# A change to a kernel

A Trainium2 kernel in raw Bass. Each change is traced through the code before it is run; then its result is given, and at the end why.

## The inputs

From the reference program:

~~~python
D_MODEL = 1024
BATCH = 1
SEQ = 256
DEPTH = 2
N_MIXERS = 4
Q_BLOCK = 128
GATHER_CHUNK = 16
MAX_POS_OFFSET = 4096
MLA_HEADS = 8
MLA_NOPE = 128
MLA_ROPE = 64
MLA_V = 128
MLA_Q_RANK = 256
MLA_KV_RANK = 256
ROPE_BASE = 10000.0
MOBA_HEADS = 8
MOBA_HD = 128
MOBA_BLOCK = 256
MOBA_TOPK = 3
NSA_HEADS = 8
NSA_GROUPS = 2
NSA_HD = 128
NSA_CMP_LEN = 32
NSA_CMP_STRIDE = 16
NSA_SEL_BLOCK = 64
NSA_SEL_TOPN = 16
NSA_WINDOW = 512
NSA_FORCE_BONUS = 100.0
SB_HEADS = 8
SB_HD = 128
D_FF = 2816
CONV_W = 3
LN_EPS = 1e-5
RMS_EPS = 1e-6
NEG = -1e30
TINY = 1e-30
DEEPNORM_ALPHA = (2 * DEPTH) ** 0.25
DEEPNORM_BETA = (8 * DEPTH) ** -0.25
HEAD_DIM = 64
A_Q_HEADS = 8
A_KV_HEADS = 2
A_GROUP = A_Q_HEADS // A_KV_HEADS
WINDOW = 128
BLOCK = 128
B_HEADS = 8
A_WIDTH = A_Q_HEADS * HEAD_DIM
A_KV_WIDTH = A_KV_HEADS * HEAD_DIM
B_WIDTH = B_HEADS * HEAD_DIM
ATTN_WIDTH = A_WIDTH + B_WIDTH
ATTN_IN = sum(ATTN_SPLITS)
REL_BUCKETS = 32
REL_MAX_EXACT = 16
REL_MAX_DIST = 128
LRU_BLOCKS = 8
def setup_inputs(seed=0):
    out = dict(first_inputs(seed))
    for name, value in second_inputs(seed + 1).items():
        if name != "x":
            out[name + "_2"] = value
    return out
def setup_inputs(seed=0):
    import zlib
    import numpy as np
    out = dict(_drawn_inputs(seed))
    spreads = {}
    factors = {'ffn_conv_b': 8.0,
     'mla_q_norm': 8.0,
     'mla_kv_norm': 8.0,
     'rel_bias_2': 8.0,
     'norm_g_2': 7.186,
     'ada_b_2': 3.603,
     'attn_sinks_2': 64.0,
     'attn_b_f_2': 4.105,
     'lru_conv_b_2': 6.17,
     'lru_w_a_2': 3.219,
     'lru_b_a_2': 64.0,
     'lru_b_x_2': 33.728}
    for name, (base, spread) in spreads.items():
        noise = np.random.default_rng([zlib.crc32(name.encode()), seed]).standard_normal(out[name].shape)
        drawn = base * np.exp(spread * noise) if base else spread * noise
        out[name] = __import__('jax').numpy.asarray(drawn.astype(out[name].dtype))
    for name, factor in factors.items():
        out[name] = (out[name] * factor).astype(out[name].dtype)
    return out
~~~

## The kernel

This version passes the check below. Parts that the changes do not touch are left out, as marked.

~~~python
from contextlib import ExitStack
import numpy as np
import concourse.bass as bass
from concourse import mybir
P = 128
D = 1024
KT = D // P
S = 256
QB = S // P
DFF = 2816
FT = DFF // P
FI = FT // 2
# ... lines 13 to 88 left out
def weight_stream(w):
    out = []
    def cols(key, src, n0, n=256, copies=1):
        out.append((key, [(src[:, n0:n0 + n].rearrange("(k p) c -> p k c", p=P), i * n) for i in range(copies)],
                    n * copies))
    def rows2(name, src):
        for m in range(4):
            out.append(((name, m), [(src[m * 256:(m + 1) * 256, :].rearrange("(k p) c -> p k c", p=P), 0)], D))
    def ffn(i):
        for it in range(FI + 1):
# ... lines 99 to 170 left out
def build(nc, w, consts, out):
# ... lines 172 to 181 left out
    mods, first_half = modulation_stream(w)
    NG = 1 + max(g for g, _, _ in mods)
# ... lines 184 to 192 left out
    mod_sem = [f"mod_early{n}" if n in early else f"mod_early{n % 4 * 2 + 1}" if n in halved else f"mod_in{n % MODRAW}"
               for n in range(len(mods))]
    mod_place = [(n % 4 // 2, n % 2 * D) if n in halved else (n % MODRAW, 0) for n in range(len(mods))]
# ... lines 196 to 201 left out
    mod_landed = [sum(16 * len(mods[m][2]) for m in range(n + 1) if mod_sem[m] == mod_sem[n]) for n in range(len(mods))]
    with ExitStack() as ctx:
# ... lines 204 to 206 left out
        def sem(name):
            if name not in sems:
                sems[name] = ctx.enter_context(nc.semaphore(name))
            return sems[name]
# ... lines 211 to 218 left out
        x = sb("x", [P, QB * D])
        grow = sb("grow", [P, D])
# ... lines 221 to 269 left out
        mod_width = [D] + [max(sum(src.shape[1] for src, _ in parts) for h, _, parts in mods if h == g)
                           for g in range(1, NG)]
        mod_end = [1 + max(n for n, (h, _, _) in enumerate(mods) if h == g) for g in range(NG)]
        parts_before = [sum(mod_width[:g]) // (4 * P) for g in range(NG)]
        row_parts = {1: (0, 1), 3: (0, 1), 5: (0, 1), 6: (2, 3), 8: (0, 1), 10: (0, 1)}
        def xrows(t, h=None):
            return x[:, t * D:(t + 1) * D] if h is None else x[:, t * D + 512 * h:t * D + 512 * h + 512]
        def qrows(t, h):
            return qz[:, t * D + 512 * h:t * D + 512 * h + 512]
        gain_row = [bias[:, 4 * S:8 * S], bias[:, 4 * S:8 * S], vv[:, 0:D], of[:, 0:D]]
        offset_row = [vv[:, 0:D], kk[:, 8 * S:12 * S], vv[:, D:2 * D], of[:, D:2 * D]]
        final_row = kk[:, 8 * S:12 * S]
        f_log, f_abs, f_exp, f_half, f_term = (prob[:, 512 + 32 * i:544 + 32 * i] for i in range(5))
        not_later = prob[:, 6 * P:7 * P]
        f_wide = prob[:, 7 * P:9 * P]
        def by_token(ap):
            return ap.rearrange("p (t r) -> p t r", t=2)
        def query_quad(m):
            return (of, qz)[m][:, 4 * S:8 * S].rearrange("p (n o s) -> p n o s", n=2, o=2)
        def forget_query(h):
            return tiles((of, qz)[h // 4], 4 + h % 4, 5 + h % 4)
        half_rows = [slice(0, 64), slice(64, P)]
        def gained_rows(t, h):
            return kk[:, 1024 * t + 512 * h:1024 * t + 512 * h + 512]
        last_unit = [unit0("mla_o", 3) + 1, unit0("ffo", 0, FI - 1) + 1, unit0("moba_o", 3) + 1,
                     unit0("ffo", 1, FI - 1) + 1, unit0("attn_o", 3) + 1, unit0("lru_o", 3) + 1]
        gate_row = [w["mod_b"][0:1, 2 * D:3 * D], w["mod_b"][0:1, 5 * D:6 * D], w["mod_b"][1:2, 2 * D:3 * D],
                    w["mod_b"][1:2, 5 * D:6 * D], w["ada_b_2"][0:1, 2 * D:3 * D], w["ada_b_2"][1:2, 2 * D:3 * D]]
        N_SUM, N_SQ, N_PIVOT, N_MEAN, N_DIFF, N_ND, N_OFF, N_STD, N_R, N_NB = 0, 2, 4, 5, 6, 7, 8, 9, 10, 11
        N_DUMMY, N_EPS = 20, 21
        turn_index = {n: i for i, n in enumerate(sorted((0, 1, 2, 4, 5)))}
        def nst(t, a, n=1):
            return nstat[:, 24 * t + a:24 * t + a + n]
        HIGH_ACT, HIGH_DVE = (3, 5, 7), (0, 1, 2, 4, 6)
        norm_src = {0: "x", 1: "x", 2: "x", 4: "q", 5: "q"}
        norm_h = {0: 1, 1: 2, 2: 3, 4: 4, 5: 5}
        norm_projection = {0: 0, 1: 1, 2: 2, 4: 3, 5: 4}
        def stage(name, n):
            return sem(name + ("_rows" if n == 4 else ""))
        def order(n):
            return 0 if n == 4 else n - (n > 4)
        def h_slot(m):
            return bank[4 + m // 2][:, (m % 2) * S:(m % 2 + 1) * S]
        pcol = {}
        for b, rows in enumerate(PB):
            at = b * P
            for name, n in rows:
                pcol[name] = cols[:, at:at + n]
                at += n
        c_act = small[:, 0:16]
        lam8 = small[:, 16:24]
        posq = small[:, 24:26]
        def unit_ap(ring, u):
            return ring[:, (u % UNITS) * UL:(u % UNITS) * UL + unit_len[u]]
        w_hi_f, w_lo_f = w_hi[:, :, :].rearrange("p a b -> p (a b)"), w_lo[:, :, :].rearrange("p a b -> p (a b)")
        def hi(u):
            return unit_ap(w_hi_f, u)
        def lo(u):
            return unit_ap(w_lo_f, u)
        def raw_unit(u):
            at = (u % 2) * unit_len[u - 1]
            return raw[:, u // 2 % RAW, at:at + unit_len[u]]
        HEAD = {"mla": 0, "moba": 8, "swa": 16, "fgt": 24}
        SCALE = {"mla": (NOPE + ROPE) ** -0.5, "moba": 128 ** -0.5, "swa": HD2 ** -0.5, "fgt": HD2 ** -0.5}
        turn_keys = [("moba_in", i) for i in range(12)] + [("f", 0), ("a_kv", 0)]
        turn_keys += [(n, m) for n in ("a_q", "b_q", "b_k", "b_v") for m in range(2)]
        turn_keys += [(n, m) for n in ("a_gate", "xr", "l_gate") for m in range(4)]
        turn_banks = [0, 1, 2, 3, 0, 1, 2, 3, 7, 4, 5, 6] + [0, 1, 2, 3, 4, 5, 6, 7, 4, 5] + [6, 7, 4, 5]
        turn_banks += [0, 1, 2, 3, 0, 1, 2, 3]
        turn_of = {key: n for n, key in enumerate(turn_keys)}
        bank_of = {key: bank[b] for key, b in zip(turn_keys, turn_banks)}
        turn_before = {key: max([i + 1 for i in range(n) if turn_banks[i] == turn_banks[n]], default=0)
                       for n, key in enumerate(turn_keys)}
        split0 = unit0("mla_o", 0)
        beside_units = {
            "mla": {t: split0 + u - AHEAD for t, u in enumerate((0, 2, 2, 2, 3, 4, 5, 6, 7, 9), -1)},
            "moba": {t: unit0("moba_in", 9) + t for t in range(6)} | {t: unit0("moba_o", 0) + t - 6 for t in range(6, 10)},
            "swa": {t: unit0("b_q", 0) + t for t in range(10)},
            "fgt": {t: unit0("a_gate", 1) + t for t in range(6)} | {t: unit0("attn_o", 0) + t - 7 for t in (7, 8)},
        }
        gate_raw = [None, tiles(qz, 0, 2), tiles(qz, 2, 4), tiles(kk, 0, 2)]
# ... lines 351 to 355 left out
        def first_slot(k):
            return modraw[:, k // 2, k % 2 * D:k % 2 * D + D] if k < 4 else (vv, of)[k // 2 - 2][:, k % 2 * D:k % 2 * D + D]
        def early_slot(n):
            return bias[:, n * D:n * D + D] if n < 2 else first_slot(n - 2)
# ... lines 360 to 363 left out
        def _(sp):
# ... lines 365 to 392 left out
            for n in (0, 2, 4, 6):
                sp.wait_ge(sem("first_summed"), max(n - 1, 5))
                sp.dma_start(row_halves(early_slot(n)), mods[n][2][0][0]).then_inc(sem(f"mod_early{n}"), 16)
# ... lines 396 to 415 left out
            for n in range(RAW + 2, len(chunks)):
                free_chunk(n)
                weights(n)
            for t, h, made in ((0, 0, "out_dve"), (0, 1, "out_act"), (1, 0, "out_dve")):
                sp.wait_ge(sem(made), t + 1)
                sp.dma_start(out[0, t * P:(t + 1) * P, 512 * h:512 * h + 512], qrows(t, h)).then_inc(
                    sem("stored"), 16)
            sp.wait_ge(sem("stored"), 48)
            sp.wait_ge(sem("stored_last"), 16)
        N_PARAM = sum(len(rows) for rows in PB) - 2
        @block.gpsimd
        def _(pool):
            pool.memset(ones[:, :], 1.0).then_inc(sem("ones"), 1)
            def modulation(a, b):
                for n in range(a, b):
                    pool.wait_ge(sem("mod_summed"), freed_by(n))
                    half, base = mod_place[n]
                    for src, at in mods[n][2]:
                        pool.dma_start(modraw[:, half, base + at:base + at + src.shape[1]], src).then_inc(
                            sem(mod_sem[n]), 16)
            for k in (1, 3, 5, 7):
                if k == 3:
                    pool.dma_start(x[:, :].rearrange("p (t f) -> p t f", t=2),
                                   w["x"][0].rearrange("(t p) f -> p t f", p=P)).then_inc(sem("x_in"), 16)
                pool.dma_start(row_halves(first_slot(k)), first_half[k]).then_inc(sem(f"first_in{k}"), 16)
            pool.dma_start(relb[0:BUCKETS, :], w["rel_bias_2"]).then_inc(sem("relb_in"), 16)
            for n in (1, 3, 5, 7):
                pool.wait_ge(sem("first_summed"), min(n + 4, KT))
                pool.dma_start(row_halves(early_slot(n)), mods[n][2][0][0]).then_inc(sem(f"mod_early{n}"), 16)
            modulation(KT, KT + 2)
            pool.wait_ge(sem("bias_row"), 1)
            pool.dma_start(ebias, probT[0:8, 0:CAUSAL].rearrange("h (q j) -> h q j", q=1).broadcast_to(
                [8, SKEW, CAUSAL])).then_inc(sem("ebias_out"), 16)
            modulation(KT + 2, 4 * KT)
            pool.wait_ge(sem("dist_ready"), 2)
            def alibi_table(h):
                if h >= 2:
# ... lines 453 to 462 stand in the diff
            alibi_table(HEADS - 1)
            modulation(7 * KT - 2, 8 * KT)
            pool.wait_ge(sem("head_out"), 16)
            pool.wait_ge(sem("x_updated"), 3)
            pool.memset(vv[:, :], 0.0).then_inc(sem("vv_zero"), 1)
            pool.wait_ge(sem("ebias_out"), 16)
            pool.wait_ge(sem("alibi"), 8)
            pool.wait_ge(sem("q_rotated"), 2)
            for a in range(0, P, SKEW):
                src = bass.AP(ebias.tensor, P - 1 - a, [[CAUSAL - 1, SKEW], [SKEW * CAUSAL, 8], [1, S]])
# ... lines 473 to 479 stand in the diff
            def start_unit(u):
                pe.wait_ge(sem("w_hi_ready"), u + 1 - split0)
                pe.wait_ge(sem("w_lo_ready"), u + 1 - split0)
            def start_whole(u):
                pe.wait_ge(sem(f"w_in{u // 2 % RAW}_{u % 2}"), landed[u // 2])
            def feature_product(dst, u, cut, a_hi, a_lo, first, last):
                pe.matmul(dst, cut(hi(u)), a_hi, start=first, stop=False, skip_group_check=True)
                pe.matmul(dst, cut(hi(u)), a_lo, start=False, stop=False, skip_group_check=True)
                return pe.matmul(dst, cut(lo(u)), a_hi, start=False, stop=last, skip_group_check=True)
            def token_product(dst, u, cut, a_hi, a_lo, first, last):
                pe.matmul(dst, a_hi, cut(hi(u)), start=first, stop=False, skip_group_check=True)
                pe.matmul(dst, a_hi, cut(lo(u)), start=False, stop=False, skip_group_check=True)
                return pe.matmul(dst, a_lo, cut(hi(u)), start=False, stop=last, skip_group_check=True)
            def wait_high(i, m):
                if m in HIGH_ACT:
                    pe.wait_ge(sem("h_hi_act"), len(HIGH_ACT) * i + HIGH_ACT.index(m) + 1)
                else:
                    pe.wait_ge(sem("h_hi_dve"), len(HIGH_DVE) * i + HIGH_DVE.index(m) + 1)
            def rising_product(dst, u, k, kt, width, step, e):
                a_hi, a_lo = tiles(h_hi, kt, kt + 1), tiles(h_lo, kt, kt + 1)
                parts = range(width // step)
                for f in parts:
                    at = k * width + f * step
                    out = dst[0:step, f * S:(f + 1) * S]
                    pe.matmul(out, hi(u)[:, at:at + step], a_hi, start=kt == 0 and f == 0, stop=False,
                              skip_group_check=True)
                    pe.matmul(out, lo(u)[:, at:at + step], a_hi, start=False, stop=False, skip_group_check=True)
                pe.wait_ge(sem("h_ready"), 8 * e - 8 + kt + 1)
                for f in parts:
                    at = k * width + f * step
                    out = dst[0:step, f * S:(f + 1) * S]
                    ins = pe.matmul(out, hi(u)[:, at:at + step], a_lo, start=False, stop=kt == KT - 1,
                                    skip_group_check=True)
                return ins
            def columns_unit(key, i, dst, a, width=256, e=None):
                u = unit0(*key) + i
                step = min(width, P)
# ... lines 517 to 568 left out
                    ins.then_inc(sem("fold_turned"), 1)
                    fold_n[0] += 1
            def keep_busy(count):
                for _ in range(count):
                    pe.matmul(bank[0][:, 0:S], o_hi[:, 0:P], tiles(o_hi, 0, 1), start=True, stop=True,
                              skip_group_check=True)
            def norm_turns(n):
                src = x if norm_src[n] == "x" else qz
                i, p = turn_index[n], norm_projection[n]
                pe.wait_ge(sem("fold_summed"), fold_n[0])
                fillers = 5
                if n in (2, 4):
                    fold({2: 6, 4: 8}[n], (2, 3), {2: (2, 3), 4: (0, 1)}[n])
                    fillers = 0
                keep_busy(fillers)
                pe.wait_ge(sem("acc_read"), 4 * p + 3)
                keep_busy(fillers)
                pe.wait_ge(sem("acc_read"), 4 * p + 4)
                keep_busy(fillers)
                if n == 4:
                    pe.wait_ge(sem("x_full"), 1)
                    keep_busy(8)
                    pe.wait_ge(sem("x_full"), 3)
                    keep_busy(8)
                    pe.wait_ge(sem("x_full"), 4)
                    keep_busy(8)
                    for half in range(2):
                        for t in range(2):
                            if t:
                                pe.wait_ge(sem("xn_dve"), 2 * i + 1 + half)
                            else:
                                pe.wait_ge(sem("xn_act"), 2 * i + 1 + half)
                            for m in range(4 * half, 4 * half + 4):
                                ins = pe.transpose(h_slot(m)[:, t * P:(t + 1) * P],
                                                   src[:, t * D + m * P:t * D + (m + 1) * P], ident)
                                if t and m % 2:
                                    ins.then_inc(sem("xn_turned"), 1)
                    return
                for t in range(2):
                    if t:
                        pe.wait_ge(stage("offset_ready", n), 2 * order(n) + 2)
                        keep_busy(5)
                        pe.wait_ge(stage("rooted", n), 2 * order(n) + 2)
                        keep_busy(5)
                    for m in range(KT):
                        if m % 4 == 0:
                            if t:
                                pe.wait_ge(sem("xn_dve"), 2 * i + 1 + m // 4)
                            else:
                                pe.wait_ge(sem("xn_act"), 2 * i + 1 + m // 4)
                        if t == 0 and m % 2 == 0:
                            pe.wait_ge(sem("acc_read"), 4 * norm_projection[n] + m // 2 + 1)
                        ins = pe.transpose(h_slot(m)[:, t * P:(t + 1) * P], src[:, t * D + m * P:t * D + (m + 1) * P],
                                           ident)
                        if t and m % 2:
                            ins.then_inc(sem("xn_turned"), 1)
            def score(kind, scores, h):
                g = HEAD[kind] + h
                if h >= 2:
                    pe.wait_ge(sem("shifted"), g - 1)
                b = bank[h % 2]
                ops = scores(h)
                for i, (q, k) in enumerate(ops):
                    pe.matmul(b[:, 0:P], q[:, 0:P], k[:, 0:P], start=i == 0, stop=i == len(ops) - 1,
                              skip_group_check=True)
                for i, (q, k) in enumerate(ops):
                    ins = pe.matmul(b[:, P:CAUSAL], q[:, P:S], k[:, 0:S], start=False, stop=i == len(ops) - 1,
                                    skip_group_check=True)
                ins.then_inc(sem("scores"), 1)
            def attention(kind, scores, value, pair, beside):
                h0 = HEAD[kind]
                for t in range(HEADS + 2):
                    if t + 1 < HEADS:
                        score(kind, scores, t + 1)
                    if 1 <= t <= HEADS:
                        g = h0 + t - 1
                        pe.wait_ge(sem("prob_ready"), g + 1)
                        if t >= 2:
                            pe.wait_ge(sem("probT_ready"), g)
                        for i in range(3):
                            ins = pe.transpose(bank[2][:, i * P:(i + 1) * P],
# ... lines 650 to 741 left out
            for m in range(KT):
                for t in range(2):
                    at = (m % 2) * S + t * P
                    ins = pe.transpose(bank[4 + m // 2][:, at:at + P], x[:, t * D + m * P:t * D + (m + 1) * P],
# ... lines 746 to 1013 left out
            gates(1)
            pe.wait_ge(sem("turn_read"), turn_of[("xr", 3)] + 1)
            columns_chunk(("l_gate", 2), bank[l_gate_banks[2]], (h_hi, h_lo))
            columns_chunk(("l_gate", 3), bank[l_gate_banks[3]], (h_hi, h_lo))
            pe.wait_ge(sem("rg_read"), 16)
            pe.wait_ge(sem("turn_read"), turn_of[("l_gate", 1)] + 1)
            out_projection("lru_o", 10)
        @block.scalar
        def _(act):
            nxt = [split0]
            def ahead(u):
                while nxt[0] <= min(u, NU - 1):
                    v = nxt[0]
                    act.wait_ge(sem(f"w_in{v // 2 % RAW}_{v % 2}"), landed[v // 2])
                    if v >= split0 + UNITS:
                        act.wait_ge(sem("w_used"), v - UNITS + 1)
                    act.activation(hi(v), raw_unit(v), ACT.Copy).then_inc(sem("w_hi_ready"), 1)
                    nxt[0] += 1
            def product(*key):
                u = unit0(*key) + 1
                ahead(u + AHEAD)
                act.wait_ge(sem("w_used"), u + 1)
            def gate_bias(p):
                act.dma_start(grow[:, :], gate_row[p].broadcast_to([P, D])).then_inc(sem("grow_in"), 16)
            def ln_rows(n):
                act.dma_start(gain_row[n], w["ln_g"][n // 2, n % 2:n % 2 + 1, :].broadcast_to([P, D])).then_inc(
                    sem("rows_in"), 16)
                act.dma_start(offset_row[n], w["ln_b"][n // 2, n % 2:n % 2 + 1, :].broadcast_to([P, D])).then_inc(
                    sem("rows_in"), 16)
            def sqrt_table():
                act.activation(nst(0, N_DUMMY), ones[:, 0:1], ACT.Sqrt)
            def squares(n, t, h, centre=False):
                if centre:
                    ins = act.activation(qrows(t, h), xrows(t, h), ACT.Square, bias=nst(t, N_PIVOT),
                                         accum_out=nst(t, N_SQ + h))
                else:
                    ins = act.activation(qrows(t, h), xrows(t, h), ACT.Square, accum_out=nst(t, N_SQ + h))
                ins.then_inc(stage("squared", n), 1)
            def centred_squares(n, t, h):
                if h == 0:
                    act.wait_ge(sem("pivot"), 2 * n + t + 1)
                else:
                    act.wait_ge(sem("z_ready"), 4 * n + 2 * t + 2)
                squares(n, t, h, True)
            def root(n, t):
                act.wait_ge(stage("squared", n), 4 * order(n) + 2 * t + 2)
                act.wait_ge(stage("offset_ready", n), 2 * order(n) + t + 1)
                act.activation(nst(t, N_STD), nst(t, N_SQ + 1), ACT.Sqrt, bias=nst(t, N_OFF), scale=1.0 / D).then_inc(
                    stage("rooted", n), 1)
            def normed(n, t, h):
                act.wait_ge(stage("recip_ready", n), 2 * order(n) + t + 1)
                if norm_src[n] == "x":
                    ins = act.activation(xrows(t, h), xrows(t, h), ACT.Identity, bias=nst(t, N_NB), scale=nst(t, N_R))
                else:
                    ins = act.activation(qrows(t, h), xrows(t, h), ACT.Copy, scale=nst(t, N_R))
                ins.then_inc(sem("xn_act"), 1)
            def evict(n):
                e, i = norm_h[n], turn_index[n]
                def high(m):
                    act.wait_ge(sem("h_evicted"), 8 * i + m + 1)
                    act.activation(tiles(h_hi, m, m + 1), tiles(hf, m, m + 1), ACT.Copy).then_inc(
                        sem("h_hi_act"), 1)
                act.wait_ge(sem("coefs"), e + 1)
                for m in range(KT):
                    if m % 2 == 0:
                        act.wait_ge(sem("xn_turned"), 4 * i + m // 2 + 1)
                    act.activation(tiles(hf, m, m + 1), h_slot(m), ACT.Identity,
                                   bias=lncol[:, 16 * e + 8 + m:16 * e + 9 + m],
                                   scale=lncol[:, 16 * e + m:16 * e + m + 1]).then_inc(sem("h_evicted"), 1)
                    if m - 1 in HIGH_ACT:
                        high(m - 1)
                high(KT - 1)
            def layer_norm(n):
                centred_squares(n, 0, 0)
                centred_squares(n, 0, 1)
                root(n, 0)
                centred_squares(n, 1, 0)
                normed(n, 0, 0)
                normed(n, 0, 1)
                centred_squares(n, 1, 1)
                root(n, 1)
                evict(n)
            def rms_squares(n, p, t):
                for h in range(2):
                    act.wait_ge(sem("z_ready"), 4 * p + 2 * t + h + 1)
                    squares(n, t, h)
            def rms_norm(n, p):
# ... lines 1101 to 1203 left out
            act.activation(nst(1, N_DUMMY), ones[:, 0:1], ACT.Silu)
# ... lines 1205 to 1397 left out
            def first_taps(m):
# ... lines 1399 to 1405 left out
                if m == 1:
                    act.wait_ge(sem("h_ready"), 40)
                    act.dma_start(final_row, w["final_g_2"].rearrange("(o f) -> o f", o=1).broadcast_to(
                        [P, D])).then_inc(sem("final_in"), 16)
# ... lines 1410 to 1491 left out
            def out_rows(t, count):
                act.wait_ge(sem("gained"), count)
                act.wait_ge(stage("recip_ready", 6), 2 * order(6) + t + 1)
                act.activation(qrows(t, 1), gained_rows(t, 1), ACT.Copy, scale=nst(t, N_R)).then_inc(sem("out_act"), 1)
            rms_squares(6, 5, 0)
            root(6, 0)
            act.wait_ge(sem("z_ready"), 23)
            squares(6, 1, 0)
            out_rows(0, 2)
            act.wait_ge(sem("z_ready"), 24)
# ... lines 1502 to 1507 left out
        def _(dve):
# ... lines 1509 to 1515 left out
            def ahead(u):
                while nxt[0] <= min(u, NU - 1):
                    v = nxt[0]
                    dve.wait_ge(sem("w_hi_ready"), v + 1 - split0)
                    dve.tensor_tensor(lo(v), raw_unit(v), hi(v).bitcast(F32), ALU.subtract).then_inc(
# ... lines 1521 to 1530 left out
            def modulate(count):
                for n in range(mod_n[0], mod_n[0] + count):
                    g, k, _ = mods[n]
# ... lines 1534 to 1545 left out
                    else:
                        dve.wait_ge(sem("mod_summed"), n)
                        ins = dve.scalar_tensor_tensor(acc, src, ck, acc, ALU.mult, ALU.add)
                    ins.then_inc(sem("mod_summed"), 1)
                mod_n[0] += count
            def fold(g, b, parts=range(4)):
                width = mod_width[g] // (4 * P)
                rows = row_parts.get(g, ())
                for part in parts[:width]:
# ... lines 1555 to 1557 left out
                    if part in rows:
                        dve.wait_ge(sem("grow_in"), 16 * gate_of[g] + 16)
                        dst = grow[:, part % 2 * 512:part % 2 * 512 + 512]
                        dve.tensor_tensor(dst, src, dst, ALU.add).then_inc(sem("fold_summed"), 1)
                    else:
                        at = 16 * g + 4 * part
                        dve.tensor_reduce(modc[:, at:at + 4], src.rearrange("p (i c) -> p i c", i=4),
                                          AX.X, ALU.add).then_inc(sem("fold_summed"), 1)
# ... lines 1566 to 1569 left out
                dve.wait_ge(sem("fold_summed"), fold_n[0])
                name, r, n = fold_bias[g]
                at = 16 * g + 4 * own[0]
                link(dve.tensor_tensor(modc[:, at:at + n], modc[:, at:at + n], pcol[name][:, r:r + n], ALU.add))
            def mod8(g, half):
                return modc[:, 16 * g + 8 * half:16 * g + 8 * half + 8]
            def coefficients(e, shift, scale, gain=None, offset=None):
                cs, ct = lncol[:, 16 * e:16 * e + 8], lncol[:, 16 * e + 8:16 * e + 16]
                link(dve.tensor_scalar(cs, scale, 1.0, None, ALU.add))
                if offset is not None:
                    link(dve.tensor_tensor(ct, offset, cs, ALU.mult))
                    link(dve.tensor_tensor(ct, ct, shift, ALU.add))
                else:
                    link(dve.tensor_copy(ct, shift))
                if gain is not None:
                    link(dve.tensor_tensor(cs, cs, gain, ALU.mult))
                dve.nop().then_inc(sem("coefs"), 1)
            def out_projection(name, after=lambda i: None):
                u0 = unit0(name, 0)
                for i in range(row_units[name] // 2, 4):
                    ahead(min(u0 + 2 * i + 1 + AHEAD, u0 + KT - 1 + TAIL - 1))
                    after(i)
            def block_sum(p, b, layer):
                t, h = b // 2, b % 2
                if b == 0:
                    dve.wait_ge(sem("fold_summed"), fold_n[0])
                if b < 3:
                    dve.wait_ge(sem("acc_done"), 3 * p + b + 1)
                else:
                    dve.wait_ge(sem("w_used"), last_unit[p] + 1)
                tmp = prob[:, 512 * (b % 2):512 * (b % 2) + 512]
                dve.tensor_tensor(tmp, bank[4 + b][:, :], grow[:, 512 * h:512 * h + 512], ALU.mult).then_inc(
                    sem("acc_read"), 1)
                dve.wait_ge(sem("acc_read"), 4 * p + b + 1)
                if layer:
                    dve.scalar_tensor_tensor(xrows(t, h), xrows(t, h), ALPHA, tmp, ALU.mult, ALU.add,
                                             accum_out=nst(t, N_SUM + h)).then_inc(sem("z_ready"), 1)
# ... lines 1607 to 1615 stand in the diff
                link(dve.scalar_tensor_tensor(nst(t, N_ND), nst(t, N_DIFF), nst(t, N_DIFF), nst(0, N_EPS), ALU.mult,
                                              ALU.subtract))
                dve.wait_ge(stage("squared", n), 4 * order(n) + 2 * t + 1)
                dve.scalar_tensor_tensor(nst(t, N_OFF), nst(t, N_SQ), 1.0 / D, nst(t, N_ND), ALU.mult,
                                         ALU.subtract).then_inc(stage("offset_ready", n), 1)
                dve.tensor_scalar(nst(t, N_MEAN), nst(t, N_SUM), nst(t, N_SUM + 1), 1.0 / D, ALU.add, ALU.mult)
            def rms_offset(n, t):
                dve.wait_ge(stage("squared", n), 4 * order(n) + 2 * t + 1)
                dve.tensor_scalar(nst(t, N_OFF), nst(t, N_SQ), 1.0 / D, RMS_EPS, ALU.mult, ALU.add).then_inc(
                    stage("offset_ready", n), 1)
            def inverse(n, t):
                dve.wait_ge(stage("rooted", n), 2 * order(n) + t + 1)
                ins = dve.reciprocal(nst(t, N_R), nst(t, N_STD))
                if n < 3 and t == 0:
                    link(ins)
                    ins = dve.tensor_scalar(nst(t, N_NB), nst(t, N_MEAN), nst(t, N_R), -1.0, ALU.mult, ALU.mult)
                ins.then_inc(stage("recip_ready", n), 1)
                dve.wait_ge(stage("recip_ready", n), 2 * order(n) + t + 1)
            def low(n):
                i = turn_index[n]
                for m in range(KT):
                    dve.wait_ge(sem("h_evicted"), 8 * i + m + 1)
                    if m in HIGH_DVE:
                        at = len(HIGH_DVE) * i + HIGH_DVE.index(m) + 1
                        dve.tensor_copy(tiles(h_hi, m, m + 1), tiles(hf, m, m + 1)).then_inc(sem("h_hi_dve"), 1)
                        dve.wait_ge(sem("h_hi_dve"), at)
                    else:
                        dve.wait_ge(sem("h_hi_act"), len(HIGH_ACT) * i + HIGH_ACT.index(m) + 1)
                    dve.tensor_tensor(tiles(h_lo, m, m + 1), tiles(hf, m, m + 1),
                                      tiles(h_hi, m, m + 1).bitcast(F32), ALU.subtract).then_inc(sem("h_ready"), 1)
                ahead(last_unit[norm_projection[n]] + TAIL)
            def normed(n):
                for h in range(2):
                    if norm_src[n] == "x":
                        ins = dve.tensor_scalar(xrows(1, h), xrows(1, h), nst(1, N_MEAN), nst(1, N_R), ALU.subtract,
                                                ALU.mult)
                    else:
                        ins = dve.tensor_scalar(qrows(1, h), xrows(1, h), nst(1, N_R), None, ALU.mult)
                    ins.then_inc(sem("xn_dve"), 1)
            def layer_norm(n):
                block_sum(n, 0, True)
                pivot(n, 0)
# ... lines 1658 to 1660 left out
                pivot(n, 1)
# ... lines 1662 to 1667 left out
            def update(n, step):
# ... lines 1669 to 1672 left out
                else:
                    ins = dve.tensor_tensor(xrows(t), xrows(t), offset_row[n], ALU.add)
# ... lines 1675 to 1688 left out
            def layer_then_rms_norm():
                def centered(t):
                    dve.wait_ge(sem("squared"), 12 + 2 * t + 2)
                    for h in range(2):
                        link(dve.scalar_tensor_tensor(xrows(t, h), xrows(t, h), nst(t, N_MEAN),
                                                      gain_row[3][:, 512 * h:512 * h + 512], ALU.subtract, ALU.mult))
                def finished(t):
                    for h in range(2):
                        dve.scalar_tensor_tensor(xrows(t, h), xrows(t, h), nst(t, N_R),
                                                 offset_row[3][:, 512 * h:512 * h + 512], ALU.mult,
                                                 ALU.add).then_inc(sem("x_full"), 1)
                block_sum(3, 0, True)
                pivot(3, 0)
# ... lines 1702 to 1704 left out
                pivot(3, 1)
# ... lines 1706 to 1722 left out
            def attention(kind, pair, bias_of, beside=lambda t: None, after=lambda t: None):
                h0 = HEAD[kind]
                units = beside_units[kind]
                for t in range(-1, HEADS + 2):
# ... lines 1727 to 1729 left out
                    if h < HEADS:
# ... lines 1731 to 1738 left out
                        dve.tensor_tensor_reduce(p[:, 0:P], b[:, 0:P], own, 1.0, NEG, ALU.add, ALU.max,
                                                 st[:, 0:1]).then_inc(sem("row_max"), 1)
                        dve.tensor_tensor_reduce(p[:, P:CAUSAL], b[:, P:CAUSAL], both, 1.0, NEG, ALU.add, ALU.max,
# ... lines 1742 to 1756 left out
                    if h < HEADS:
                        dve.wait_ge(sem("exped"), 2 * g + 2)
                        if kind == "swa":
                            dve.wait_ge(sem("sink_ready"), h + 1)
                            link(dve.tensor_tensor(st[:, 4:6], st[:, 4:6], st[:, 8:10], ALU.add))
                        dve.reciprocal(st[:, 6:8], st[:, 4:6]).then_inc(sem("inverse_ready"), 1)
                    if t >= 2 and not pair:
                        o = t - 2
                        dve.wait_ge(sem("o_hi_ready"), h0 + o + 1)
                        dve.tensor_tensor(tiles(o_lo, o, o + 1), bank[3][:, 0:S], tiles(o_hi, o, o + 1).bitcast(F32),
                                          ALU.subtract).then_inc(sem("o_ready"), 1)
# ... lines 1768 to 1773 left out
            def ffn(l):
                w01 = pcol[f"conv_w{l}"]
                for i in range(FI):
# ... lines 1777 to 1779 left out
                    for t in range(2):
# ... lines 1781 to 1783 left out
                        dve.scalar_tensor_tensor(c[:, 1:S], a[:, 0:S - 1], w01[:, FT + f:FT + f + 1], c[:, 1:S],
                                                 ALU.mult, ALU.add).then_inc(sem("ff_tap"), 1)
                    for t in range(2):
# ... lines 1787 to 1789 left out
                        dve.scalar_tensor_tensor(c[:, 2:S], a[:, 0:S - 2], w01[:, f:f + 1], c[:, 2:S],
                                                 ALU.mult, ALU.add).then_inc(sem("ff_conv"), 1)
# ... lines 1792 to 1796 left out
                    dve.tensor_tensor(tiles(o_lo, s, s + 2), tiles(gated, s, s + 2),
                                      tiles(o_hi, s, s + 2).bitcast(F32), ALU.subtract).then_inc(
# ... lines 1799 to 1811 left out
            def log1p(dst, e, t):
                a, b = t
                link(dve.tensor_scalar(a, e, 2.0, None, ALU.add))
# ... lines 1815 to 1818 left out
                for i in (13, 11, 9, 7, 5, 3):
                    link(dve.scalar_tensor_tensor(b, b, 1.0 / i, a, ALU.add, ALU.mult))
                link(dve.scalar_tensor_tensor(dst, b, 1.0, dst, ALU.add, ALU.mult))
            def angles():
                link(dve.tensor_scalar(turns, angle, 1 / (2 * np.pi), MAGIC, ALU.mult, ALU.add))
                link(dve.tensor_scalar(turns, turns, -MAGIC, None, ALU.add))
                src = angle
                for part in TURN:
                    link(dve.scalar_tensor_tensor(sin, turns, -part, src, ALU.mult, ALU.add))
# ... lines 1828 to 1830 left out
                dve.tensor_scalar(cos, cos, -1.0, np.pi / 2, ALU.mult, ALU.add).then_inc(sem("turned_angles"), 2)
            link(dve.memset(nst(0, N_EPS), LN_EPS))
            dve.memset(relb[BUCKETS:BUCKETS + 1, :], NEG).then_inc(sem("relb_pad"), 1)
            dve.wait_ge(sem("c_act"), 1)
            for k in range(KT):
# ... lines 1836 to 1839 left out
                else:
                    dve.wait_ge(sem("first_summed"), k)
                    ins = dve.scalar_tensor_tensor(acc, src, c_act[:, k:k + 1], acc, ALU.mult, ALU.add)
                ins.then_inc(sem("first_summed"), 1)
            def first_coefficients(i):
                columns = of_half(modc[:, 0:16], i)
                link(dve.tensor_tensor(columns, columns, of_half(pcol["mod_b"][:, 0:16], i), ALU.add))
                link(dve.tensor_scalar(lncol[:, 4 * i:4 * i + 4], modc[:, 8 + 4 * i:12 + 4 * i], 1.0, None, ALU.add))
                dve.tensor_copy(lncol[:, 8 + 4 * i:12 + 4 * i], modc[:, 4 * i:4 * i + 4]).then_inc(sem("first_coefs"), 1)
            for j in range(2):
                dve.wait_ge(sem("first_turned"), j + 1)
                dve.tensor_reduce(modc[:, 8 * j:8 * j + 4], bank[2 + j][:, :].rearrange("p (i c) -> p i c", i=4), AX.X,
                                  ALU.add).then_inc(sem("first_folded"), 1)
# ... lines 1853 to 1856 left out
            for part in (1, 3):
                n = fold_n[0]
                dve.wait_ge(sem("fold_turned"), n + 1)
                dve.tensor_reduce(modc[:, 4 * part:4 * part + 4], bank[4 + n][:, :].rearrange("p (i c) -> p i c", i=4),
                                  AX.X, ALU.add).then_inc(sem("fold_summed"), 1)
# ... lines 1862 to 1887 left out
            link(dve.tensor_tensor(tiles(kk, 7, 8), tiles(kk, 5, 6), tiles(kk, 6, 7), ALU.add))
# ... lines 1889 to 1892 left out
            def rotate(j):
# ... lines 1894 to 1898 left out
                dve.tensor_tensor(tiles(of, 2 * j, 2 * j + 2), tiles(kk, 8, 10), tiles(kk, 10, 12),
                                  ALU.add).then_inc(sem("q_rotated"), 1)
# ... lines 1901 to 1903 left out
            for t, (a, b) in enumerate(((0, P), (P, CAUSAL))):
                link(dve.tensor_scalar(dist[:, a:b], pos[:, 0:b - a], posq[:, t:t + 1], None, ALU.subtract))
                link(magnitude(dist[:, a:b], dist[:, a:b]))
                dve.tensor_tensor(dist[:, a:b], dist[:, a:b], mask[:, a:b], ALU.subtract).then_inc(
# ... lines 1908 to 1966 left out
            for c in range(2):
                dve.scalar_tensor_tensor(f_wide.rearrange("p (t c r) -> p t c r", t=2, c=2)[:, :, c, 0:16],
                                         by_token(f_half), -2.0, by_token(f_log), ALU.mult,
                                         ALU.add).then_inc(sem("f_log"), 1)
# ... lines 1971 to 1986 left out
            def query_decay(m, o):
                rows = half_rows[1 - o]
                dve.tensor_scalar(query_quad(m)[rows, :, o, :], row_times(rstd[:, 0:S], 2)[rows],
                                  const(C_COL + 4)[rows], const(C_COL + 5)[rows], ALU.mult,
                                  ALU.add).then_inc(sem("decay_ready"), 1)
            dve.wait_ge(sem("bias_in"), 16 * (P // SKEW))
            dve.wait_ge(sem("attn_in"), 16 * 3)
            def swa_after(t):
                if t + 1 < HEADS:
                    h = t + 1
                    rows = half_rows[1 - h % 2]
                    dve.tensor_scalar(tiles(kk, 4 + h, 5 + h)[rows], rstd[rows, 0:S], const(C_SELF + h)[rows],
                                      const(C_SEL1 + h)[rows], ALU.mult, ALU.add).then_inc(sem("decay_ready"), 1)
# ... lines 2000 to 2019 left out
            def o_low(src, m, count):
                dve.wait_ge(sem("o_hi_ready"), count + m + 1)
                dve.tensor_tensor(tiles(o_lo, 2 * m, 2 * m + 2), tiles(src, 2 * m, 2 * m + 2),
                                  tiles(o_hi, 2 * m, 2 * m + 2).bitcast(F32), ALU.subtract).then_inc(
# ... lines 2024 to 2046 left out
            link(dve.scalar_tensor_tensor(small[:, 80:88], small[:, 56:64], 2.0, small[:, 80:88], ALU.mult, ALU.add))
# ... lines 2048 to 2056 left out
            def xc_low(m):
                dve.wait_ge(sem("xc_hi"), m + 1)
                dve.tensor_tensor(tiles(o_lo, 2 * m, 2 * m + 2), tiles(kk, 2 * m, 2 * m + 2),
                                  tiles(o_hi, 2 * m, 2 * m + 2).bitcast(F32), ALU.subtract).then_inc(
                                      sem("xc_ready"), 1)
            def branch(m):
# ... lines 2063 to 2065 left out
                for j in (2, 1, 0):
                    for t in range(2):
# ... lines 2068 to 2071 left out
                        ins = dve.scalar_tensor_tensor(c[:, back:S], a[:, 0:S - back],
                                                       cw[:, 8 * j + f:8 * j + f + 1], c[:, back:S], ALU.mult,
                                                       ALU.add)
# ... lines 2075 to 2085 left out
            def ratio(i):
                a, b = 4 * i, 4 * i + 4
                dve.wait_ge(sem("decay_exp"), 2 * i + 2)
                dve.scalar_tensor_tensor(tiles(of, a, b), tiles(of, a, b), 1.0, tiles(bias, a, b), ALU.add,
# ... lines 2090 to 2099 left out
            def scans(i):
# ... lines 2101 to 2104 left out
                for n in range(a, b):
                    dve.tensor_tensor_scan(tiles(bias, n, n + 1), tiles(qz, n, n + 1), tiles(vv, n, n + 1), 0.0,
                                           ALU.mult, ALU.add).then_inc(sem("scanned"), 1)
# ... lines 2108 to 2161 left out
            dve.wait_ge(sem("z_ready"), 21)
# ... lines 2163 to 2165 left out
            dve.wait_ge(sem("z_ready"), 22)
# ... lines 2167 to 2170 left out
            dve.tensor_scalar(qrows(0, 0), gained_rows(0, 0), nst(0, N_R), None, ALU.mult).then_inc(sem("out_dve"), 1)
            block_sum(5, 3, False)
            rms_offset(6, 1)
            dve.wait_ge(sem("z_ready"), 24)
            gained(1, 1)
            inverse(6, 1)
            dve.scalar_tensor_tensor(qrows(1, 0), xrows(1, 0), nst(1, N_R), final_row[:, 0:512], ALU.mult,
# ... lines 2178 to 2183 left out
def kernel(**inputs):
# ... lines 2185 to 2195 left out
    out = nc.dram_tensor("out_x", (1, S, D), F32, kind="ExternalOutput").ap()
# ... lines 2197 to 2199 left out
~~~

## The check

Each version is built for the chip and then run in the instruction-level simulator with its race detector on. The run must end, and the outputs must be finite and agree with the reference within bounds. A version can fail by a data race, a semaphore race, a deadlock, NaN or inf, wrong values, a read of memory that it has not written, or a refusal by the build. The simulator fills memory that was never written with NaN and refuses most reads of bytes that still belong to an earlier tile. The race detector takes semaphore waits and drains, with what follows from them, as order. Queue order serves between TensorE's matmuls and transposes, except in the row-tile case below; on another engine it does not order a compute instruction's write after an earlier compute instruction's read, whatever the distance. It also counts as data races, when nothing orders them, two engines on one PSUM bank and 32-partition quadrant, reads included; two matmuls from different row tiles of one tiling mode into one bank and quadrant; and two Pool instructions in which different Q7 cores both read or both write the same 16 partitions, the cores being counted from each operand's start partition. A wait on an engine's compute instruction covers its earlier compute instructions. Most reads of SBUF or PSUM bytes last written under another tensor's name are refused, padding included.

## Change 1, to the kernel above

~~~diff
--- before.py
+++ after.py
@@ -453,10 +453,27 @@
                     pool.wait_ge(sem("shifted"), 8 + h - 1)
                 pool.tensor_scalar(alibi[h % 2], dist, -(2.0 ** -(h + 1)) / SCALE["moba"], None,
                                    ALU.mult).then_inc(sem("alibi"), 1)
+            def first_statistics(n):
+                def scalars(dst, src, a, b, op0, op1):
+                    return pool.tensor_scalar(nst(0, dst), nst(0, src), a, b, op0, op1)
+                pool.wait_ge(sem("z_ready"), 4 * n + 1)
+                pool.tensor_scalar(nst(0, N_PIVOT), nst(0, N_SUM), -2.0 / D, None, ALU.mult).then_inc(sem("pivot"), 1)
+                pool.wait_ge(sem("z_ready"), 4 * n + 2)
+                scalars(N_DIFF, N_SUM + 1, nst(0, N_SUM), 1.0 / D, ALU.subtract, ALU.mult).then_inc(sem("first_stats"), 1)
+                scalars(N_MEAN, N_SUM, nst(0, N_SUM + 1), 1.0 / D, ALU.add, ALU.mult).then_inc(sem("first_stats"), 1)
+                pool.wait_ge(sem("first_stats"), 3 * (n // 2) + 2)
+                scalars(N_ND, N_DIFF, nst(0, N_DIFF), nst(0, N_EPS), ALU.mult, ALU.subtract).then_inc(
+                    sem("first_stats"), 1)
+                pool.wait_ge(sem("first_stats"), 3 * (n // 2) + 3)
+                pool.wait_ge(stage("squared", n), 4 * order(n) + 1)
+                scalars(N_OFF, N_SQ, 1.0 / D, nst(0, N_ND), ALU.mult, ALU.subtract).then_inc(
+                    stage("offset_ready", n), 1)
             pool.wait_ge(sem("w_used"), unit0("ukv", 1) + 2)
             alibi_table(0)
             alibi_table(1)
-            modulation(4 * KT, 7 * KT - 3)
+            modulation(4 * KT, 5 * KT + 4)
+            first_statistics(1)
+            modulation(5 * KT + 4, 7 * KT - 3)
             for h in range(2, HEADS - 1):
                 alibi_table(h)
             modulation(7 * KT - 3, 7 * KT - 2)
@@ -473,7 +490,9 @@
                 pool.dma_start(grid(bias[a:a + SKEW, :], 8), src).then_inc(sem("bias_in"), 16)
                 if a // SKEW % 2:
                     modulation(8 * KT + a // SKEW // 2, 8 * KT + a // SKEW // 2 + 1)
-            modulation(9 * KT, len(mods))
+            modulation(9 * KT, 9 * KT + 2)
+            first_statistics(3)
+            modulation(9 * KT + 2, len(mods))
         @block.tensor
         def _(pe):
             fold_n = [0]
@@ -1607,9 +1626,13 @@
                 else:
                     dve.tensor_tensor(xrows(t, h), xrows(t, h), tmp, ALU.add).then_inc(sem("z_ready"), 1)
             def pivot(n, t):
+                if n in (1, 3) and t == 0:
+                    return
                 dve.wait_ge(sem("z_ready"), 4 * n + 2 * t + 1)
                 dve.tensor_scalar(nst(t, N_PIVOT), nst(t, N_SUM), -2.0 / D, None, ALU.mult).then_inc(sem("pivot"), 1)
             def offset(n, t):
+                if n in (1, 3) and t == 0:
+                    return
                 dve.wait_ge(sem("z_ready"), 4 * n + 2 * t + 2)
                 link(dve.tensor_scalar(nst(t, N_DIFF), nst(t, N_SUM + 1), nst(t, N_SUM), 1.0 / D, ALU.subtract,
                                        ALU.mult))
~~~

### Trace

1. The diff, hunk by hunk.
 - Pool gains `first_statistics(n)`. It reads `N_SUM`, `N_SUM + 1`, `N_SQ` and `N_EPS` of `nstat` (t=0), writes `N_PIVOT`, `N_DIFF`, `N_MEAN`, `N_ND` and `N_OFF`, and increments `pivot`, `first_stats` (a new name) and the `offset_ready` stage.
 - `modulation(4 * KT, 7 * KT - 3)` is split at 5*8+4 = 44, with `first_statistics(1)` between the two parts.
 - The last `modulation` is split at 74, with `first_statistics(3)` between.
 - DVE `pivot(n, t)` and `offset(n, t)` return at once for n in (1, 3) with t = 0.

2. Legality of the operands. All new operands are [P, 1] float columns of `nstat` in SBUF, so Pool touches no PSUM. The two-operator form with a per-partition scalar is used on DVE in the same way, and Pool already runs `tensor_scalar` for `alibi`. Every Q7 core reads and writes its own 16 partitions only, so no cross-core pair arises. This closes by the operands themselves.

3. The arithmetic. The old `N_ND` was DIFF*DIFF - EPS; the new one is (DIFF * DIFF) subtract EPS. The new `N_OFF` is SQ * 1/D - ND, and `N_MEAN` is (SUM + SUM1) * 1/D. The formulas are the same.

4. `first_stats` counts. For n=1, DIFF gives 1 and MEAN gives 2; the wait is 3*(1//2)+2 = 2. ND gives 3 and the wait is 3. For n=3, DIFF gives 4, MEAN 5, wait 3*1+2 = 5, ND 6, wait 6. All increments come from Pool, and each wait needs every increment issued so far. The counts hold.

5. Reads of earlier data. `wait_ge(sem("z_ready"), 4 * n + 1)` is 5 for n=1: four from norm 0 and the first of norm 1. `N_SUM` is written by the `scalar_tensor_tensor` that increments `z_ready`, and at 6 `N_SUM + 1` is there. `N_EPS` is set by DVE at the start and a wait on a later DVE instruction covers it. `N_SQ` is waited by `squared` >= 4*order+1, order(1)=1, so 5. These reads are ordered.

6. Does `offset_ready` mix its increments? For n=1 Pool raises it from 2 to 3, and DVE `offset(1, 1)` to 4. The visible DVE body waits `squared` >= 4*1+2+1 = 7, a count ACT reaches only after `root(1, 0)`, which waits `offset_ready` >= 3. So Pool's increment comes first. This count is ordered by ACT.

7. Does `pivot` mix its increments? After norm 0 the count is 2 (DVE, both). For n=1, Pool's increment is meant to give 3, and DVE's `pivot(1, 1)` to give 4. ACT waits `act.wait_ge(sem("pivot"), 2 * n + t + 1)`: 3 before the squares of t=0 and 4 for t=1. Formerly both increments were on one DVE queue. Now the third can come from Pool or from DVE, unless DVE's `pivot(1, 1)` is ordered after Pool's.

8. What DVE waits for before `pivot(1, 1)`. The printed body is `block_sum(n, 0, True)`, `pivot(n, 0)`, three omitted lines, `pivot(n, 1)`. `pivot(n, 1)` waits `z_ready` >= 4n+3 = 7, so the third block sum must have been issued; blocks 1 and 2 take two of the three lines. The remaining line has room for `offset(n, 0)`, which must precede any `inverse(n, 0)`. An `inverse(n, 0)`, which would wait on `rooted` and so on Pool, does not fit beside them. The three lines are not shown, so this rests on the count.

9. Waits inside `block_sum`. They are `fold_summed` (PE/DVE), `acc_done` (PE), `w_used` (PE) and DVE's own `acc_read`. The PE products behind `acc_done` are out-projection work for p=1 and read nothing of the statistics. So none leads back to Pool's pivot. The body of `offset(n, 0)` used to wait `squared` >= 4*order+1, which ACT reaches only after `pivot` >= 2n+1; that wait has gone with the early return on DVE.

10. The interleaving, run by hand with n=1. DVE issues block 0 (`z_ready` 5), block 1 (6), block 2 (7), then `pivot(1, 1)`. Pool at that time may still stand in `modulation(4 * KT, 5 * KT + 4)` or before its `z_ready` 5 wait. Then DVE's increment takes `pivot` from 2 to 3, and ACT passes the wait for 3 and reads `nst(0, N_PIVOT)`, which Pool has not written for this norm. On a schedule where Pool is prompt, 3 is Pool's. So two unordered increments can meet the wait for 3. The Trainium skill's big-picture page says engines run in parallel and synchronise only by semaphores, so nothing else orders Pool's queue against DVE's.

11. The same for n=3: the count before is 6, ACT waits 7, and Pool and DVE `pivot(3, 1)` (after `z_ready` 15) both can give it; `layer_then_rms_norm` likewise leaves three lines between `pivot(3, 0)`'s block and `pivot(3, 1)`.

12. `N_MEAN` for n=3. `centered(t)` waits `squared` >= 14 and reads `nst(0, N_MEAN)`; ACT's squares depend on `pivot` and `z_ready`, not on Pool's `N_MEAN`. Where it is called is left out, so an earlier wait on `rooted` cannot be excluded; it remains a possible data race. For n=1, `inverse` reads `N_MEAN` after `rooted`, which follows Pool's `offset_ready`, issued after `first_stats` >= 3. That one closes.

13. Deadlock. Pool waits `z_ready` 5 with modulations from 44 on unissued. With eight entries per group, norm 1's gate and the next shift and scale reach about 39. Whether DVE consumes past 43 before that block sum is in unprinted calls, so no cycle is shown.

14. Weighing. The `pivot` fault is met first, at norm 1, and exists whatever the timing, since no order joins the two increments; stale `N_PIVOT` data is its consequence. The `N_MEAN` suspicion comes later and depends on hidden lines. The forecast is a semaphore race on `pivot`.

Verdict before the run: it fails with a semaphore race (chance of passing: 9 in 100).

### Result

The version failed with a semaphore race.

~~~text
SemaphoreRace: DVE (I-9623) increments semaphore 147:pivot from 3 to 4 and is not ordered after Activation (I-7657)'s wait for it >= 3, which can be met by Pool (I-557) (incremented it to 3) and also by this update: on hardware the wait may pass after either.
~~~

## Trying a fix

Steps 7 and 10 found this fault: DVE (I-9623) is `pivot(1, 1)`, whose raise of `pivot` from 3 to 4 is unordered beside Pool's raise to 3, so Activation's wait for 3 can pass on either. Step 11 names the twin at norm 3; step 12's `N_MEAN` read also lacks printed order.

~~~diff
--- before.py
+++ after.py
@@ -1630,4 +1630,6 @@
                     return
                 dve.wait_ge(sem("z_ready"), 4 * n + 2 * t + 1)
+                if n in (1, 3):
+                    dve.wait_ge(sem("pivot"), 2 * n + 1)
                 dve.tensor_scalar(nst(t, N_PIVOT), nst(t, N_SUM), -2.0 / D, None, ALU.mult).then_inc(sem("pivot"), 1)
             def offset(n, t):
@@ -1635,4 +1637,6 @@
                     return
                 dve.wait_ge(sem("z_ready"), 4 * n + 2 * t + 2)
+                if n in (1, 3):
+                    dve.wait_ge(stage("offset_ready", n), 2 * order(n) + 1)
                 link(dve.tensor_scalar(nst(t, N_DIFF), nst(t, N_SUM + 1), nst(t, N_SUM), 1.0 / D, ALU.subtract,
                                        ALU.mult))
@@ -1713,4 +1717,6 @@
                 def centered(t):
                     dve.wait_ge(sem("squared"), 12 + 2 * t + 2)
+                    if t == 0:
+                        dve.wait_ge(sem("first_stats"), 5)
                     for h in range(2):
                         link(dve.scalar_tensor_tensor(xrows(t, h), xrows(t, h), nst(t, N_MEAN),
~~~

DVE now raises `pivot` to 4 or 8 only after Pool's 3 or 7, the increments Activation's wait counts. `offset_ready` gets the same order for t = 1, and `centered(0)` waits for 5 on `first_stats`, which includes norm 3's `N_MEAN`. Pool needs only `z_ready` and `squared` values raised earlier, so a cycle could come only through the modulations queued before `first_statistics`, whose consumers are partly unprinted. That is the main risk. Chance of passing: 80 in 100.

The patched version passed the check.

The run confirms that the patched version passes; it was not run on a chip. The `pivot` wait cures the fault and costs DVE some freedom to run ahead of Pool. The other two waits were not tested alone; by step 6, norm 1's `offset_ready` wait adds order already present. "Pool needs only `z_ready` and `squared` values" is incomplete: `first_statistics` also waits on `first_stats`, which Pool itself raises.

## Why change 1 failed

The message reports that DVE's increment is not ordered after Activation's wait. For `pivot`, whose increments are all 1 and whose waits are all >=, an increment that a wait did not count must be ordered after that wait, or after the increments it counted. In the passing kernel both increments came from DVE's own stream. `offset(n, 0)`, likely placed before `pivot(n, 1)` in omitted lines, also waited for `squared`, which Activation raises only past its `pivot` wait. A chip is exposed too: the Trainium skill's big-picture page says engines meet only through semaphores, so a late Pool would leave Activation reading a stale pivot (not run).

The trace in hindsight. Step 10 decided it, and it holds. Steps 8 and 11 counted omitted lines, and step 13's "reach about 39" is a guess. The patched version passed with DVE waiting for Pool before `pivot(n, 1)`, so step 13's cycle did not arise there. Step 6 traced `offset_ready` for norm 1 only. For norm 3, that order and step 12's `N_MEAN` read rest on omitted lines; the patched version waits for both, so its pass does not show whether either was a second fault.

To carry over. When one of several increments of a counted semaphore moves to another engine, check for each wait on an intermediate count whether the other engine's next increment could supply it first, and which waits an early return removed that had kept them in order.
